# A change to a kernel

A Trainium2 kernel in Tile. Each change is traced through the code before it is run; then its result is given, and at the end why.

## The inputs

From the reference program:

~~~python
D_MODEL = 2048
BATCH = 1
SEQ = 256
DEPTH = 1
CHUNK = 64
HEAD_DIM = 128
MIX_WIDTH = D_MODEL
N_HEADS_FOX = MIX_WIDTH // (2 * HEAD_DIM)
N_HEADS_SB = MIX_WIDTH // (2 * HEAD_DIM)
WIDTH_FOX = N_HEADS_FOX * HEAD_DIM
WIDTH_SB = N_HEADS_SB * HEAD_DIM
IN_COLS = 3 * WIDTH_FOX + N_HEADS_FOX + 3 * WIDTH_SB
D_FF = ((8 * D_MODEL // 3 + 255) // 256) * 256
CONV_WIDTH = 3
Q_BLOCK = 128
EPS = 1e-6
kernel_name = "fox_stickbreak_hybrid_convffn"
_drawn_inputs = setup_inputs
def setup_inputs(seed: int = 0) -> dict:
    key = jax.random.key(seed)
    ks = jax.random.split(key, 14)
    nrm = jax.random.normal
    f32 = jnp.float32
    return {
        "x": nrm(ks[0], (BATCH, SEQ, D_MODEL), f32),
        "attn_norm": 1.0 + 0.02 * nrm(ks[1], (DEPTH, D_MODEL), f32),
        "w_in": nrm(ks[2], (DEPTH, D_MODEL, IN_COLS), f32) * D_MODEL ** -0.5,
        "b_forget": 3.0 + 0.5 * nrm(ks[3], (DEPTH, N_HEADS_FOX), f32),
        "q_norm": 1.0 + 0.02 * nrm(ks[4], (DEPTH, HEAD_DIM), f32),
        "k_norm": 1.0 + 0.02 * nrm(ks[5], (DEPTH, HEAD_DIM), f32),
        "out_norm_fox": 1.0 + 0.02 * nrm(ks[6], (DEPTH, WIDTH_FOX), f32),
        "out_norm_sb": 1.0 + 0.02 * nrm(ks[7], (DEPTH, WIDTH_SB), f32),
        "w_out": nrm(ks[8], (DEPTH, MIX_WIDTH, D_MODEL), f32) * MIX_WIDTH ** -0.5,
        "ffn_norm": 1.0 + 0.02 * nrm(ks[9], (DEPTH, D_MODEL), f32),
        "w_up": nrm(ks[10], (DEPTH, D_MODEL, 2 * D_FF), f32) * D_MODEL ** -0.5,
        "conv_w": nrm(ks[11], (DEPTH, CONV_WIDTH, 2 * D_FF), f32) * CONV_WIDTH ** -0.5,
        "conv_b": 0.02 * nrm(ks[12], (DEPTH, 2 * D_FF), f32),
        "w_down": nrm(ks[13], (DEPTH, D_FF, D_MODEL), f32) * D_FF ** -0.5,
    }
def setup_inputs(seed=0):
    import zlib
    import numpy as np
    out = dict(_drawn_inputs(seed))
    spreads = {}
    factors = {'q_norm': 6.291,
     'k_norm': 5.396,
     'out_norm_fox': 5.074,
     'out_norm_sb': 5.313,
     'ffn_norm': 4.844,
     'conv_b': 5.169}
    for name, (base, spread) in spreads.items():
        noise = np.random.default_rng([zlib.crc32(name.encode()), seed]).standard_normal(out[name].shape)
        drawn = base * np.exp(spread * noise) if base else spread * noise
        out[name] = __import__('jax').numpy.asarray(drawn.astype(out[name].dtype))
    for name, factor in factors.items():
        out[name] = (out[name] * factor).astype(out[name].dtype)
    return out
~~~

## The kernel

This version passes the check below. Lines that stand in the diff are not repeated here, as marked.

~~~python
# ... lines 1 to 3 stand in the diff
from concourse import mybir
from concourse._compat import with_exitstack
F32 = mybir.dt.float32
F32R = mybir.dt.float32r
AF = mybir.ActivationFunctionType
ALU = mybir.AluOpType
AX = mybir.AxisListType
P = 128
D = 2048
S = 256
NT = S // P
KT = D // P
HD = 128
NH = 8
WF = NH * HD
IN_COLS = 6 * WF + NH
DFF = 5632
NFT = DFF // P
# ... lines 22 to 30 stand in the diff
def hybrid_layer(
    ctx: ExitStack,
    tc: tile.TileContext,
    x: bass.AP,
    attn_norm: bass.AP,
    w_in: bass.AP,
    b_forget: bass.AP,
    q_norm: bass.AP,
    k_norm: bass.AP,
    out_norm_fox: bass.AP,
    out_norm_sb: bass.AP,
    w_out: bass.AP,
    ffn_norm: bass.AP,
    w_up: bass.AP,
    conv_w: bass.AP,
    conv_b: bass.AP,
    w_down: bass.AP,
    cst: bass.AP,
    out: bass.AP,
):
    nc = tc.nc
    act, dve = nc.scalar, nc.vector
    act.preload_act_table_set("natural_log_exp_and_others")
    xf = x.rearrange("b s d -> (b s) d")
    of = out.rearrange("b s d -> (b s) d")
    wi, wo, wu, wd = w_in[0], w_out[0], w_up[0], w_down[0]
    const = ctx.enter_context(tc.tile_pool(name="const", bufs=1))
    wpool = ctx.enter_context(tc.tile_pool(name="wpool", bufs=3))
    big = ctx.enter_context(tc.tile_pool(name="big", bufs=1))
    small = ctx.enter_context(tc.tile_pool(name="small", bufs=4))
    psa = ctx.enter_context(tc.tile_pool(name="psa", bufs=4, space=bass.MemoryType.PSUM))
# ... lines 62 to 97 stand in the diff
        u = small.tile([P, n], F32, name="rs_u", tag=f"rs_u{n}")
        dve.tensor_scalar(a, ss, scale, EPS, op0=ALU.mult, op1=ALU.add)
        act.activation(y, a, AF.Ln)
        act.activation(y, y, AF.Exp, scale=-0.5)
        dve.tensor_tensor(u, a, y, op=ALU.mult)
        dve.tensor_tensor(u, u, y, op=ALU.mult)
# ... lines 104 to 146 stand in the diff
        lo = wpool.tile([P, 2048], F32R, name="w_lo", tag="w_lo", bufs=2)
        n = a * b
        r3 = raw[:, :n].rearrange("p (a b) -> p a b", a=a)
        with tc.high_priority(offset=AHEAD):
            nc.sync.dma_start(r3, src)
            act.copy(hi[:, :n], raw[:, :n])
            dve.tensor_tensor(lo[:, :n], raw[:, :n], f32(hi[:, :n]), op=ALU.subtract)
        return (
            hi[:, :n].rearrange("p (a b) -> p a b", a=a),
            lo[:, :n].rearrange("p (a b) -> p a b", a=a),
# ... lines 157 to 167 stand in the diff
                lh = lhs(k + i)
                for t in range(NT):
                    lhi = lh[:, 0, t * P : (t + 1) * P]
                    llo = lh[:, 1, t * P : (t + 1) * P]
                    o = acc[t][:, :cols]
                    nc.tensor.matmul(o, lhi, hi[:, i, :], start=first, stop=False)
# ... lines 174 to 256 stand in the diff
            o = oT[group * NH + h]
            act.activation(o[:, 0, :], po, AF.Identity, scale=g[:, h : h + 1])
            dve.scalar_tensor_tensor(
                o[:, 1, :], po, g[:, h : h + 1], f32(o[:, 0, :]), op0=ALU.mult, op1=ALU.subtract
            )
            if h == 0:
                act.activation(ssq[group], po, AF.Square)
            else:
# ... lines 265 to 282 stand in the diff
            l = small.tile([P, NT], F32, name="l", tag="l")
            pr = tmp.tile([P, 3, P], F32, name="pr", tag="pr")
            p0, p1 = pr[:, 0, :], pr[:, 1:3, :].rearrange("p a b -> p (a b)")
            act.activation(p0, s0, AF.Exp, bias=nm[:, 0:1], accum_out=l[:, 0:1])
            act.activation(p1, s1, AF.Exp, bias=nm[:, 1:2], accum_out=l[:, 1:2])
            rl = small.tile([P, NT], F32, name="rl", tag="rl")
# ... lines 289 to 317 stand in the diff
            ps = psb.tile([P, 3, P], F32, name="ps_z", tag="s")
            z0, z1 = ps[:, 0:2, :].rearrange("p a b -> p (a b)"), ps[:, 2, :]
            zz = ps.rearrange("p a b -> p (a b)")
            mm = nc.tensor.matmul
            mm(z0, k[:, :P], q, start=True, stop=False)
            mm(z1, k[:, P:], q[:, P:], start=False, stop=False)
            mm(ps[:, 0, :], identR, maskS, start=False, stop=False)
            mm(z1, identR, maskS, start=False, stop=True)
            e = tmp.tile([P, 3 * P], F32, name="e", tag="pr")
# ... lines 327 to 390 stand in the diff
    for u in up:
        dve.memset(u[:, 0:2], 0.0)
    n_up = 0
    def convolved(ps, f):
        nonlocal n_up
        u = up[n_up % nu]
        n_up += 1
        t2 = ff.tile([P, S], F32, name="t2", tag="t2", bufs=3)
        act.copy(t2, ps[:, S:])
        dve.tensor_tensor(t2, ps[:, :S], t2, op=ALU.add)
        dve.tensor_tensor(u[:, 2:], t2, R, op=ALU.mult)
        a = ff.tile([P, S], F32, name="cv", tag="cv", bufs=6)
        act.activation(
            a, u[:, 2:], AF.Identity, scale=ccol[:, 2, f : f + 1], bias=ccol[:, 3, f : f + 1]
        )
        for w in range(2):
            dve.scalar_tensor_tensor(
# ... lines 408 to 434 stand in the diff
        for f in range(f_lo, f_hi, 2):
            gate = up_pair(f)
            val = up_pair(NFT + f)
            for j in range(2):
                sg = ff.tile([P, S], F32, name="sg", tag="sg")
                act.activation(sg, gate[j], AF.Silu)
                dve.tensor_tensor(sg, sg, val[j], op=ALU.mult)
                g2 = ff.tile([P, 2, S], F32R, name="g2", tag="g2", bufs=24)
                act.copy(g2[:, 0, :], sg)
                dve.tensor_tensor(g2[:, 1, :], sg, f32(g2[:, 0, :]), op=ALU.subtract)
                gT[f + j] = g2
        for c in range(4):
            acc = token_major(lambda k: gT[f_lo + k], wd, f_lo, f_hi - f_lo, 512 * c, 512)
            for t in range(NT):
                xs = xt[t][:, c * 512 : (c + 1) * 512]
                dve.tensor_tensor(xs, acc[t], xs, op=ALU.add)
                if n_part == len(FFN_PARTS) - 1:
                    nc.sync.dma_start(of[t * P : (t + 1) * P, c * 512 : (c + 1) * 512], xs)
def _constants():
    import numpy as np
    c = np.zeros((P, C_COLS), np.float32)
    i, j = np.arange(P)[:, None], np.arange(P)[None, :]
    c[:, C_ID : C_ID + P] = i == j
    c[:, C_TRI : C_TRI + P] = i <= j
    c[:, C_ONE : C_ONE + P] = 1.0
    c[:, C_NTRI : C_NTRI + P] = np.where(i >= j, -1.0, 0.0)
    c[:, C_NONE : C_NONE + P] = -1.0
# ... lines 462 to 468 stand in the diff
    r[:, R_01] = p < 16
    r[:, R_2] = np.where((p >= 16) & (p < 24), -1.0, 0.0)
    r[:, R_3] = np.where((p >= 24) & (p < 32), -1.0, 0.0)
    for h in range(NH):
        r[:, R_H + h] = (p % NH == h) & (p < 32)
    return c
_INS = [
    "x", "attn_norm", "w_in", "b_forget", "q_norm", "k_norm", "out_norm_fox", "out_norm_sb",
    "w_out", "ffn_norm", "w_up", "conv_w", "conv_b", "w_down",
]
_OUTS = [((1, S, D), "float32")]
def kernel(**inputs):
    import numpy as _np
    import concourse.bacc as _bacc
    import concourse.tile as _tile
    from concourse import mybir as _mybir
    from concourse.bass_utils import run_bass_kernel_spmd as _run
    nc = _bacc.Bacc("TRN2", target_bir_lowering=False, num_devices=1)
    given = {name: _np.ascontiguousarray(inputs[name]) for name in _INS}
    given["cst"] = _constants()
    arrays, args = {}, []
    for name, a in given.items():
        arrays[f"in_{name}_dram"] = a
        args.append(nc.dram_tensor(f"in_{name}_dram", a.shape, _mybir.dt.from_np(a.dtype), kind="ExternalInput").ap())
    for i, (shape, dtype) in enumerate(_OUTS):
        dt = _mybir.dt.from_np(_np.dtype(dtype))
        args.append(nc.dram_tensor(f"out_{i}_dram", shape, dt, kind="ExternalOutput").ap())
    with _tile.TileContext(nc) as tc:
        hybrid_layer(tc, *args)
    r = _run(nc, [arrays], core_ids=[0])
    got = tuple(r.results[0][f"out_{i}_dram"] for i in range(len(_OUTS)))
    return got[0]
~~~

## The check

Each version is built for the chip and then run in the instruction-level simulator with its race detector on. The run must end, and the outputs must be finite and agree with the reference within bounds. A version can fail by a data race, a semaphore race, a deadlock, NaN or inf, wrong values, a read of memory that it has not written, or a refusal by the build. The simulator fills memory that was never written with NaN and refuses most reads of bytes that still belong to an earlier tile. Tile gives a tile its slot at its first write; tiles of one tag take their slots in the order in which the code first writes them, while other ready work may be reordered; a deadlock over slots is found when the kernel is built. The race detector takes semaphore waits and drains, with what follows from them, as order. Queue order serves between TensorE's matmuls and transposes, except in the row-tile case below; on another engine it does not order a compute instruction's write after an earlier compute instruction's read, whatever the distance. It also counts as data races, when nothing orders them, two engines on one PSUM bank and 32-partition quadrant, reads included; two matmuls from different row tiles of one tiling mode into one bank and quadrant; and two Pool instructions in which different Q7 cores both read or both write the same 16 partitions, the cores being counted from each operand's start partition. A wait on an engine's compute instruction covers its earlier compute instructions. Most reads of SBUF or PSUM bytes last written under another tensor's name are refused, padding included.

## Change 1, to the kernel above

~~~diff
--- before.py
+++ after.py
@@ -1,3 +1,4 @@
+from collections import deque
 from contextlib import ExitStack
 import concourse.bass as bass
 import concourse.tile as tile
@@ -22,9 +23,12 @@
 EPS = 1e-6
 BIG = -1.0e30
 QSCALE = HD ** -0.5
-C_ID, C_TRI, C_ONE, C_NTRI, C_NONE, C_MF, C_MS, C_ROW = (P * i for i in range(8))
+C_ID, C_TRI, C_ONE = (P * i for i in range(3))
+C_ROW = 3 * P
 R_A, R_B, R_C, R_01, R_2, R_3, R_H = 0, 1, 2, 3, 4, 5, 6
-C_COLS = C_ROW + R_H + NH
+C_MF = C_ROW + R_H + NH
+C_MS, C_NTRI, C_NONE = (C_MF + P * i for i in range(1, 4))
+C_COLS = C_MF + 4 * P
 AHEAD = 200
 FFN_PARTS = [(0, 16), (16, 32), (32, 44)]
 @with_exitstack
@@ -62,36 +66,33 @@
     psb = ctx.enter_context(tc.tile_pool(name="psb", bufs=2, space=bass.MemoryType.PSUM))
     def f32(t):
         return t.bitcast(F32)
-    cs = const.tile([P, C_COLS], F32, name="cs")
-    nc.scalar.dma_start(cs[:, :P], cst[:, :P])
-    xt = [big.tile([P, D], F32, name=f"xt{t}") for t in range(NT)]
-    for c in range(4):
-        for t in range(NT):
-            nc.sync.dma_start(
-                xt[t][:, c * 512 : (c + 1) * 512],
-                xf[t * P : (t + 1) * P, c * 512 : (c + 1) * 512],
-            )
+    NC2 = 2 * NFT
+    cs = const.tile([P, C_MF], F32, name="cs")
     prow = const.tile([50, P], F32, name="prow")
-    for r, (src, n) in enumerate(
-        ((attn_norm, KT), (ffn_norm, KT), (out_norm_fox, NH), (out_norm_sb, NH), (q_norm, 1), (k_norm, 1))
-    ):
-        r0 = (0, KT, 2 * KT, 2 * KT + NH, 2 * KT + 2 * NH, 2 * KT + 2 * NH + 1)[r]
-        nc.scalar.dma_start(prow[r0 : r0 + n, :], src[0].rearrange("(n p) -> n p", p=P))
-    nc.scalar.dma_start(cs[:, P:], cst[:, P:])
+    crow = const.tile([NC2, 4, P], F32, name="crow")
     bf = const.tile([P, NH], F32, name="bf")
-    nc.scalar.dma_start(bf, b_forget.to_broadcast([P, NH]))
-    NC2 = 2 * NFT
-    crow = const.tile([NC2, 4, P], F32, name="crow")
-    nc.scalar.dma_start(crow[:, :3, :], conv_w[0].rearrange("w (n p) -> n w p", p=P))
-    nc.scalar.dma_start(crow[:, 3, :], conv_b[0].rearrange("(n p) -> n p", p=P))
+    x2 = big.tile([P, NT, D], F32, name="x2")
+    xt = [x2[:, t, :] for t in range(NT)]
+    nc.sync.dma_start(cs[:, :P], cst[:, :P])
+    nc.sync.dma_start(prow[:KT, :], attn_norm[0].rearrange("(n p) -> n p", p=P))
     ident = cs[:, C_ID : C_ID + P]
     tri = cs[:, C_TRI : C_TRI + P]
     tri_one = cs[:, C_TRI : C_TRI + 2 * P]
     ones = cs[:, C_ONE : C_ONE + P]
-    ntri = cs[:, C_NTRI : C_NTRI + P]
-    none = cs[:, C_NONE : C_NONE + P]
     def row(i):
         return cs[:, C_ROW + i : C_ROW + i + 1]
+    def load_parameters(masks):
+        r0 = KT
+        for src, n in (
+            (ffn_norm, KT), (out_norm_fox, NH), (out_norm_sb, NH), (q_norm, 1), (k_norm, 1)
+        ):
+            nc.scalar.dma_start(prow[r0 : r0 + n, :], src[0].rearrange("(n p) -> n p", p=P))
+            r0 += n
+        nc.scalar.dma_start(cs[:, P:], cst[:, P:C_MF])
+        nc.scalar.dma_start(masks, cst[:, C_MF:])
+        nc.scalar.dma_start(bf, b_forget.to_broadcast([P, NH]))
+        nc.scalar.dma_start(crow[:, :3, :], conv_w[0].rearrange("w (n p) -> n w p", p=P))
+        nc.scalar.dma_start(crow[:, 3, :], conv_b[0].rearrange("(n p) -> n p", p=P))
     def rsqrt(out_, ss, scale, n):
         a = small.tile([P, n], F32, name="rs_a", tag=f"rs_a{n}")
         y = small.tile([P, n], F32, name="rs_y", tag=f"rs_y{n}")
@@ -104,43 +105,58 @@
         dve.tensor_scalar(u, u, -0.5, 1.5, op0=ALU.mult, op1=ALU.add)
         dve.tensor_tensor(out_, y, u, op=ALU.mult)
     pcol = const.tile([P, 50], F32, name="pcol")
-    pp = psb.tile([P, 512], F32, name="pp", tag="t")
-    nc.tensor.transpose(pp[:, :50], prow, ident[:50, :50])
-    dve.tensor_copy(pcol, pp[:, :50])
-    g_attn, g_ffn = pcol[:, 0:KT], pcol[:, KT : 2 * KT]
+    ga = const.tile([P, KT], F32, name="ga")
+    g_ffn = pcol[:, KT : 2 * KT]
     g_fox, g_sb = pcol[:, 2 * KT : 2 * KT + NH], pcol[:, 2 * KT + NH : 2 * KT + 2 * NH]
     g_q, g_k = pcol[:, 48:49], pcol[:, 49:50]
+    def columns(dst, rows, n):
+        pp = psb.tile([P, 512], F32, name="pp", tag="t")
+        nc.tensor.transpose(pp[:, :n], rows, ident[:n, :n])
+        dve.tensor_copy(dst, pp[:, :n])
     hT = big.tile([P, KT, 2, S], F32R, name="hT")
-    def transposed_split(src, c, g):
-        for k2 in range(2):
-            ps = psb.tile([P, 2, S], F32, name="ps_x", tag="t")
-            for j in range(2):
-                k = 4 * c + 2 * k2 + j
-                for t in range(NT):
-                    nc.tensor.transpose(
-                        ps[:, j, t * P : (t + 1) * P], src[t][:, k * P : (k + 1) * P], ident
-                    )
-            for j in range(2):
-                k = 4 * c + 2 * k2 + j
-                act.activation(hT[:, k, 0, :], ps[:, j, :], AF.Identity, scale=g[:, k : k + 1])
-                dve.scalar_tensor_tensor(
-                    hT[:, k, 1, :], ps[:, j, :], g[:, k : k + 1], f32(hT[:, k, 0, :]),
-                    op0=ALU.mult, op1=ALU.subtract,
+    def transposed_split(k, g):
+        ps = psb.tile([P, 2, S], F32, name="ps_x", tag="t")
+        for j in range(2):
+            for t in range(NT):
+                nc.tensor.transpose(
+                    ps[:, j, t * P : (t + 1) * P], xt[t][:, (k + j) * P : (k + j + 1) * P], ident
                 )
-    for c in range(4):
-        transposed_split(xt, c, g_attn)
-    def sums_of_squares(src, ss, c):
+        for j in range(2):
+            i = k + j
+            act.activation(hT[:, i, 0, :], ps[:, j, :], AF.Identity, scale=g[:, i : i + 1])
+            dve.scalar_tensor_tensor(
+                hT[:, i, 1, :], ps[:, j, :], g[:, i : i + 1], f32(hT[:, i, 0, :]),
+                op0=ALU.mult, op1=ALU.subtract,
+            )
+    def sums_of_squares(ss, c):
         for t in range(NT):
-            junk = small.tile([P, 512], F32, name="junk", tag="junk", bufs=1)
-            act.activation(junk, src[t][:, c * 512 : (c + 1) * 512], AF.Square, accum_out=ss[:, t, c : c + 1])
-    ss1 = const.tile([P, NT, 4], F32, name="ss1")
-    for c in range(4):
-        sums_of_squares(xt, ss1, c)
-    rstd1 = const.tile([P, NT], F32, name="rstd1")
-    ssum = small.tile([P, NT], F32, name="ssum", tag="ssum")
-    dve.tensor_reduce(ssum, ss1, axis=AX.X, op=ALU.add)
-    rsqrt(rstd1, ssum, 1.0 / D, NT)
-    ccol = const.tile([P, 4, NC2], F32, name="ccol")
+            junk = tmp.tile([P, 512], F32, name="junk", tag="raw", bufs=4)
+            act.activation(junk, xt[t][:, c * 512 : (c + 1) * 512], AF.Square, accum_out=ss[:, t, c : c + 1])
+    def token_factors(ss, n):
+        rstd = const.tile([P, NT], F32, name=f"rstd{n}")
+        ssum = small.tile([P, NT], F32, name="ssum", tag="ssum")
+        dve.tensor_reduce(ssum, ss, axis=AX.X, op=ALU.add)
+        rsqrt(rstd, ssum, 1.0 / D, NT)
+        dg = []
+        for t in range(NT):
+            dg.append(small.tile([P, P], F32, name="dg", tag="dg", bufs=2))
+            dve.tensor_scalar(dg[t], ident, rstd[:, t : t + 1], None, op0=ALU.mult)
+        return rstd, dg
+    def in_every_partition(dg, n):
+        R = const.tile([P, S], F32, name=f"R{n}")
+        pr = psb.tile([P, S], F32, name="pr", tag="t")
+        for t in range(NT):
+            nc.tensor.matmul(pr[:, t * P : (t + 1) * P], ones, dg[t], start=t == 0, stop=t == NT - 1)
+        dve.tensor_copy(R, pr)
+        return R
+    waiting = deque()
+    def step():
+        for g in list(waiting)[:2]:
+            if next(g, g) is g:
+                waiting.remove(g)
+    def finish():
+        while waiting:
+            step()
     def weights(src, a, b):
         raw = wpool.tile([P, 2048], F32, name="w_raw", tag="w_raw")
         hi = wpool.tile([P, 2048], F32R, name="w_hi", tag="w_hi", bufs=2)
@@ -157,11 +173,12 @@
         )
     def rows_of(w, k0, n, c0, cols):
         return w[k0 * P : (k0 + n) * P, c0 : c0 + cols].rearrange("(k p) c -> p k c", p=P)
-    def token_major(lhs, w, k0, nk, c0, cols):
+    def token_major(lhs, w, k0, nk, c0, cols, pieces=None, before=None):
         acc = [psa.tile([P, 512], F32, name=f"acc{t}", tag="acc") for t in range(NT)]
         k = 0
-        while k < nk:
-            n = min(4, nk - k)
+        for n in pieces or [4] * (nk // 4):
+            if before:
+                before(k, n)
             hi, lo = weights(rows_of(w, k0 + k, n, c0, cols), n, cols)
             for i in range(n):
                 first, last = k + i == 0, k + i == nk - 1
@@ -174,83 +191,63 @@
                     nc.tensor.matmul(o, lhi, lo[:, i, :], start=False, stop=False)
                     nc.tensor.matmul(o, llo, hi[:, i, :], start=False, stop=last)
             k += n
+            step()
+        return acc
+    n_acc = 0
+    def feature_major(w, c0):
+        nonlocal n_acc
+        acc = []
+        for j in range(2):
+            pool, tag = (psa, "acc") if n_acc % 3 else (psb, "s")
+            acc.append(pool.tile([P, 512], F32, name="pu", tag=tag))
+        n_acc += 1
+        for kh in range(2):
+            hi, lo = weights(rows_of(w, 8 * kh, 8, c0, 2 * P), 8, 2 * P)
+            for i in range(8):
+                k = 8 * kh + i
+                for j in range(2):
+                    fs = slice(j * P, (j + 1) * P)
+                    nc.tensor.matmul(
+                        acc[j], hi[:, i, fs], hT[:, k].rearrange("p a b -> p (a b)"),
+                        start=k == 0, stop=False,
+                    )
+                    nc.tensor.matmul(
+                        acc[j][:, S:], lo[:, i, fs], hT[:, k, 0, :], start=False, stop=k == KT - 1
+                    )
+            step()
         return acc
     with ExitStack() as actx:
         at = actx.enter_context(tc.tile_pool(name="at", bufs=1))
         tmp = actx.enter_context(tc.tile_pool(name="tmp", bufs=2))
-        identR = at.tile([P, P], F32R, name="identR")
-        maskF = at.tile([P, P], F32R, name="maskF")
-        maskS = at.tile([P, P], F32R, name="maskS")
-        dve.tensor_copy(identR, ident)
-        dve.tensor_copy(maskF, cs[:, C_MF : C_MF + P])
-        dve.tensor_copy(maskS, cs[:, C_MS : C_MS + P])
-        def project(c0, cols):
-            return token_major(lambda k: hT[:, k], wi, 0, KT, c0, cols)
+        def project(c0, cols, **kw):
+            return token_major(lambda k: hT[:, k], wi, 0, KT, c0, cols, **kw)
         def scaled(dst, ps, t):
             act.activation(dst, ps, AF.Identity, scale=rstd1[:, t : t + 1])
-        vA = at.tile([P, NT, WF], F32, name="vA")
-        lf = at.tile([P, NT, NH], F32, name="lf")
-        for j in range(3):
-            acc = project(2 * WF + 344 * j, 344)
-            n = 344 if j < 2 else 336
-            for t in range(NT):
-                scaled(vA[:, t, 344 * j : 344 * j + n], acc[t][:, :n], t)
-                if j == 2:
-                    dve.scalar_tensor_tensor(
-                        lf[:, t, :], acc[t][:, 336:344], rstd1[:, t : t + 1], bf,
-                        op0=ALU.mult, op1=ALU.add,
-                    )
-        la = tmp.tile([P, NT, NH], F32, name="la", tag="la")
-        act.activation(la, lf, AF.Abs)
-        act.activation(la, la, AF.Exp, scale=-1.0)
-        act.activation(la, la, AF.Ln, bias=1.0)
-        dve.scalar_tensor_tensor(lf, lf, 0.0, la, op0=ALU.min, op1=ALU.subtract)
-        lrep = tmp.tile([P, NT, 16, NH], F32, name="lrep", tag="t1", bufs=3)
-        for t in range(NT):
-            dve.tensor_copy(lrep[:, t], lf[:, t, :].unsqueeze(1).to_broadcast([P, 16, NH]))
-        pc = psb.tile([P, 512], F32, name="pc", tag="t")
-        l0 = lrep[:, 0].rearrange("p a b -> p (a b)")
-        l1 = lrep[:, 1].rearrange("p a b -> p (a b)")
-        nc.tensor.matmul(pc[:, :S], l0, tri_one, start=True, stop=False)
-        nc.tensor.matmul(pc[:, P:S], l1, tri, start=False, stop=True)
-        chi = at.tile([P, S], F32R, name="chi")
-        clo = tmp.tile([P, S], F32, name="clo", tag="t1", bufs=3)
-        act.copy(chi, pc[:, :S])
-        dve.tensor_tensor(clo, pc[:, :S], f32(chi), op=ALU.subtract)
-        cL = at.tile([P, S], F32R, name="cL")
-        cR = at.tile([P, S], F32, name="cR")
-        ct = tmp.tile([P, S], F32, name="ct", tag="t1", bufs=3)
-        dve.tensor_scalar(ct, clo, row(R_B), row(R_C), op0=ALU.mult, op1=ALU.add)
-        dve.scalar_tensor_tensor(cL, f32(chi), row(R_A), ct, op0=ALU.mult, op1=ALU.add)
-        ct2 = tmp.tile([P, S], F32, name="ct2", tag="t1", bufs=3)
-        dve.tensor_scalar(ct2, clo, row(R_3), row(R_01), op0=ALU.mult, op1=ALU.add)
-        dve.scalar_tensor_tensor(cR, f32(chi), row(R_2), ct2, op0=ALU.mult, op1=ALU.add)
         def to_heads(dst, rows, t, scale):
             ps = psb.tile([P, 4, P], F32, name="ps_h", tag="t")
             for h in range(4):
                 nc.tensor.transpose(ps[:, h, :], rows[:, h * HD : (h + 1) * HD], ident)
             act.activation(dst[:, :, t * P : (t + 1) * P], ps, AF.Identity, scale=scale)
-        gq = const.tile([P, 1], F32, name="gq")
-        dve.tensor_scalar(gq, g_q, QSCALE, None, op0=ALU.mult)
-        def fox_rows(c0, g, name):
-            dst = at.tile([P, 4, S], F32, name=name, tag="qk", bufs=4)
-            acc = project(c0, 512)
-            for t in range(NT):
-                raw = tmp.tile([P, 512], F32, name="raw", tag="raw", bufs=3)
+        def fox_rows(acc, dst, g):
+            rows = []
+            for t in range(NT):
+                raw = tmp.tile([P, 512], F32, name="raw", tag="raw", bufs=4)
                 scaled(raw, acc[t], t)
-                sq = tmp.tile([P, 512], F32, name="sq", tag="raw", bufs=3)
+                rows.append(raw)
+            for t in range(NT):
+                raw = rows[t]
+                r3 = raw.rearrange("p (h d) -> p h d", h=4)
+                sq = tmp.tile([P, 512], F32, name="sq", tag="raw", bufs=4)
                 dve.tensor_tensor(sq, raw, raw, op=ALU.mult)
                 ss = small.tile([P, 4], F32, name="ss", tag="ss")
                 dve.tensor_reduce(ss, sq.rearrange("p (h d) -> p h d", h=4), axis=AX.X, op=ALU.add)
                 r = small.tile([P, 4], F32, name="r", tag="r")
                 rsqrt(r, ss, 1.0 / HD, 4)
-                nrm = tmp.tile([P, 512], F32, name="nrm", tag="raw", bufs=3)
-                dve.tensor_tensor(
-                    nrm.rearrange("p (h d) -> p h d", h=4), raw.rearrange("p (h d) -> p h d", h=4),
-                    r.unsqueeze(2).to_broadcast([P, 4, HD]), op=ALU.mult,
-                )
-                to_heads(dst, nrm, t, g)
-            return dst
+                dve.tensor_tensor(r3, r3, r.unsqueeze(2).to_broadcast([P, 4, HD]), op=ALU.mult)
+            yield
+            for t in range(NT):
+                to_heads(dst, rows[t], t, g)
+                yield
         oT = [at.tile([P, 2, S], F32R, name=f"oT{h}") for h in range(2 * NH)]
         ssq = [at.tile([P, S], F32, name=f"ssq{i}") for i in range(2)]
         def attended(po, h, g, group):
@@ -265,18 +262,88 @@
                 sq = tmp.tile([P, S], F32, name="osq", tag="t1", bufs=3)
                 act.activation(sq, po, AF.Square)
                 dve.tensor_tensor(ssq[group], ssq[group], sq, op=ALU.add)
-        def fox_head(h, qT, kT):
+        xp = xf.rearrange("(t p) d -> p t d", p=P)
+        def opening(k, n):
+            nc.sync.dma_start(x2[:, :, k * P : (k + n) * P], xp[:, :, k * P : (k + n) * P])
+            if k == 0:
+                columns(ga, prow[:KT, :], KT)
+            for j in range(k, k + n, 2):
+                transposed_split(j, ga)
+        acc_q0 = project(0, 512, pieces=(2, 2, 4, 4, 4), before=opening)
+        masks = tmp.tile([P, 4 * P], F32, name="masks", tag="raw", bufs=4)
+        load_parameters(masks)
+        ss1 = const.tile([P, NT, 4], F32, name="ss1")
+        for c in range(4):
+            sums_of_squares(ss1, c)
+        rstd1, dg1 = token_factors(ss1, 1)
+        columns(pcol, prow, 50)
+        identR = at.tile([P, P], F32R, name="identR")
+        masksR = at.tile([P, 4 * P], F32R, name="masksR")
+        dve.tensor_copy(identR, ident)
+        dve.tensor_copy(masksR, masks)
+        maskF, maskS, ntri = masksR[:, :P], masksR[:, P : 2 * P], masksR[:, 2 * P :]
+        gq = const.tile([P, 1], F32, name="gq")
+        dve.tensor_scalar(gq, g_q, QSCALE, None, op0=ALU.mult)
+        def heads_tile(name):
+            return at.tile([P, 4, S], F32, name=name, tag="qk", bufs=4)
+        qT0 = heads_tile("qA0")
+        waiting.append(fox_rows(acc_q0, qT0, gq))
+        step()
+        vA = at.tile([P, NT, WF], F32, name="vA")
+        lf = at.tile([P, NT, NH], F32, name="lf")
+        for j in range(3):
+            acc = project(2 * WF + 344 * j, 344)
+            n = 344 if j < 2 else 336
+            for t in range(NT):
+                scaled(vA[:, t, 344 * j : 344 * j + n], acc[t][:, :n], t)
+                if j == 2:
+                    dve.scalar_tensor_tensor(
+                        lf[:, t, :], acc[t][:, 336:344], rstd1[:, t : t + 1], bf,
+                        op0=ALU.mult, op1=ALU.add,
+                    )
+        chi = at.tile([P, S], F32R, name="chi")
+        cL = at.tile([P, S], F32R, name="cL")
+        cR = at.tile([P, S], F32, name="cR")
+        def gates():
+            la = tmp.tile([P, NT, NH], F32, name="la", tag="la")
+            act.activation(la, lf, AF.Abs)
+            act.activation(la, la, AF.Exp, scale=-1.0)
+            act.activation(la, la, AF.Ln, bias=1.0)
+            dve.scalar_tensor_tensor(lf, lf, 0.0, la, op0=ALU.min, op1=ALU.subtract)
+            lrep = tmp.tile([P, NT, 16, NH], F32, name="lrep", tag="t1", bufs=3)
+            for t in range(NT):
+                dve.tensor_copy(lrep[:, t], lf[:, t, :].unsqueeze(1).to_broadcast([P, 16, NH]))
+            yield
+            pc = psb.tile([P, 512], F32, name="pc", tag="t")
+            l0 = lrep[:, 0].rearrange("p a b -> p (a b)")
+            l1 = lrep[:, 1].rearrange("p a b -> p (a b)")
+            nc.tensor.matmul(pc[:, :S], l0, tri_one, start=True, stop=False)
+            nc.tensor.matmul(pc[:, P:S], l1, tri, start=False, stop=True)
+            clo = tmp.tile([P, S], F32, name="clo", tag="t1", bufs=3)
+            act.copy(chi, pc[:, :S])
+            dve.tensor_tensor(clo, pc[:, :S], f32(chi), op=ALU.subtract)
+            ct = tmp.tile([P, S], F32, name="ct", tag="t1", bufs=3)
+            dve.tensor_scalar(ct, clo, row(R_B), row(R_C), op0=ALU.mult, op1=ALU.add)
+            dve.scalar_tensor_tensor(cL, f32(chi), row(R_A), ct, op0=ALU.mult, op1=ALU.add)
+            ct2 = tmp.tile([P, S], F32, name="ct2", tag="t1", bufs=3)
+            dve.tensor_scalar(ct2, clo, row(R_3), row(R_01), op0=ALU.mult, op1=ALU.add)
+            dve.scalar_tensor_tensor(cR, f32(chi), row(R_2), ct2, op0=ALU.mult, op1=ALU.add)
+        waiting.append(gates())
+        step()
+        def fox_head(h, qT, kT, first):
+            while any(g in waiting for g in first):
+                yield
             ps = psb.tile([P, 3, P], F32, name="ps_s", tag="s")
             q, k = qT[:, h % 4, :], kT[:, h % 4, :]
             cRh = tmp.tile([P, S], F32R, name="cRh", tag="t1", bufs=3)
             dve.tensor_scalar(cRh, cR, row(R_H + h), None, op0=ALU.mult)
             s0, s1 = ps[:, 0, :], ps[:, 1:3, :].rearrange("p a b -> p (a b)")
             nc.tensor.matmul(s0, q[:, :P], k[:, :P], start=True, stop=False)
+            nc.tensor.matmul(s1, q[:, P:], k, start=False, stop=False)
+            nc.tensor.matmul(s0, identR, maskF, start=False, stop=False)
+            nc.tensor.matmul(ps[:, 2, :], identR, maskF, start=False, stop=False)
             nc.tensor.matmul(s0, cL[:, :P], cRh[:, :P], start=False, stop=False)
-            nc.tensor.matmul(s0, identR, maskF, start=False, stop=False)
-            nc.tensor.matmul(s1, q[:, P:], k, start=False, stop=False)
-            nc.tensor.matmul(s1, cL[:, P:], cRh, start=False, stop=False)
-            nc.tensor.matmul(ps[:, 2, :], identR, maskF, start=False, stop=True)
+            nc.tensor.matmul(s1, cL[:, P:], cRh, start=False, stop=True)
             nm = small.tile([P, NT], F32, name="nm", tag="nm")
             dve.tensor_reduce(nm[:, 0:1], s0, axis=AX.X, op=ALU.max, negate=True)
             dve.tensor_reduce(nm[:, 1:2], s1, axis=AX.X, op=ALU.max, negate=True)
@@ -289,29 +356,44 @@
             dve.reciprocal(rl, l)
             dve.tensor_scalar(p0, p0, rl[:, 0:1], None, op0=ALU.mult)
             dve.tensor_scalar(p1, p1, rl[:, 1:2], None, op0=ALU.mult)
+            yield
             pt = psb.tile([P, 3, P], F32, name="ps_p", tag="s")
             for i in range(3):
                 nc.tensor.transpose(pt[:, i, :], pr[:, i, :], ident)
             pT = tmp.tile([P, 3, P], F32, name="pT", tag="pT")
             act.copy(pT, pt)
+            yield
             po = psb.tile([P, S], F32, name="ps_o", tag="t")
             hs = slice(h * HD, (h + 1) * HD)
             nc.tensor.matmul(po, vA[:, 0, hs], pT[:, 0:2, :].rearrange("p a b -> p (a b)"), start=True, stop=False)
             nc.tensor.matmul(po[:, P:], vA[:, 1, hs], pT[:, 2, :], start=False, stop=True)
             attended(po, h, g_fox, 0)
         for half in range(2):
-            qT = fox_rows(512 * half, gq, f"qA{half}")
-            kT = fox_rows(WF + 512 * half, g_k, f"kA{half}")
+            if half:
+                qT = heads_tile("qA1")
+                waiting.append(fox_rows(project(512, 512), qT, gq))
+                step()
+            else:
+                qT = qT0
+            kT = heads_tile(f"kA{half}")
+            waiting.append(fox_rows(project(WF + 512 * half, 512), kT, g_k))
+            step()
+            first = list(waiting)
             for h in range(4 * half, 4 * half + 4):
-                fox_head(h, qT, kT)
+                waiting.append(fox_head(h, qT, kT, first))
         B0 = 3 * WF + NH
-        def sb_rows(c0, scale, name):
-            dst = at.tile([P, 4, S], F32, name=name, tag="qk", bufs=4)
-            acc = project(c0, 512)
-            for t in range(NT):
-                raw = tmp.tile([P, 512], F32, name="raw", tag="raw", bufs=3)
-                scaled(raw, acc[t], t)
-                to_heads(dst, raw, t, scale)
+        R1 = in_every_partition(dg1, 1)
+        R1q = const.tile([P, S], F32, name="R1q")
+        dve.tensor_scalar(R1q, R1, QSCALE, None, op0=ALU.mult)
+        def sb_heads(c0, scale, name):
+            dst = heads_tile(name)
+            for i in range(0, 4, 2):
+                acc = feature_major(wi, c0 + i * P)
+                for j in range(2):
+                    t2 = tmp.tile([P, S], F32, name="t2", tag="t1", bufs=3)
+                    act.copy(t2, acc[j][:, S:])
+                    dve.tensor_tensor(t2, acc[j][:, :S], t2, op=ALU.add)
+                    dve.tensor_tensor(dst[:, i + j, :], t2, scale, op=ALU.mult)
             return dst
         def sb_head(h, qT, kT, v):
             q, k = qT[:, h % 4, :], kT[:, h % 4, :]
@@ -327,64 +409,69 @@
             act.activation(e, zz, AF.Abs)
             act.activation(e, e, AF.Exp, scale=-1.0)
             act.activation(e, e, AF.Ln, bias=1.0)
-            sp = tmp.tile([P, 3, P], F32, name="sp", tag="sp")
-            dve.scalar_tensor_tensor(
-                sp.rearrange("p a b -> p (a b)"), zz, 0.0, e, op0=ALU.max, op1=ALU.add
-            )
-            mm(z0, ntri, sp[:, 0:2, :].rearrange("p a b -> p (a b)"), start=False, stop=False, skip_group_check=True)
-            mm(ps[:, 1, :], none, sp[:, 2, :], start=False, stop=False, skip_group_check=True)
-            mm(z1, ntri, sp[:, 2, :], start=False, stop=True, skip_group_check=True)
+            sp = tmp.tile([P, 3 * P], F32, name="sp", tag="sp", bufs=1)
+            dve.scalar_tensor_tensor(sp, zz, 0.0, e, op0=ALU.max, op1=ALU.add)
+            sps = tmp.tile([P, 2, 3 * P], F32R, name="sps", tag="sps")
+            act.copy(sps[:, 0, :], sp)
+            dve.tensor_tensor(sps[:, 1, :], sp, f32(sps[:, 0, :]), op=ALU.subtract)
+            yield
+            for i in range(2):
+                s = sps[:, i, :]
+                mm(z0, ntri[:, :P], s[:, : 2 * P], start=False, stop=False, skip_group_check=True)
+                mm(ps[:, 1, :], ntri[:, P:], s[:, 2 * P :], start=False, stop=False, skip_group_check=True)
+                mm(z1, ntri[:, :P], s[:, 2 * P :], start=False, stop=i == 1, skip_group_check=True)
             w = tmp.tile([P, 3, P], F32, name="w", tag="pT")
             act.activation(w, ps, AF.Exp)
+            yield
             po = psb.tile([P, S], F32, name="ps_o", tag="t")
             hs = slice((h % 4) * HD, (h % 4 + 1) * HD)
             mm(po, v[:, 0, hs], w[:, 0:2, :].rearrange("p a b -> p (a b)"), start=True, stop=False)
             mm(po[:, P:], v[:, 1, hs], w[:, 2, :], start=False, stop=True)
             attended(po, h, g_sb, 1)
         for half in range(2):
-            qT = sb_rows(B0 + 512 * half, QSCALE, f"qB{half}")
-            kT = sb_rows(B0 + WF + 512 * half, 1.0, f"kB{half}")
-            v = at.tile([P, NT, 512], F32, name=f"vB{half}", tag="vB", bufs=2)
+            qT = sb_heads(B0 + 512 * half, R1q, f"qB{half}")
+            kT = sb_heads(B0 + WF + 512 * half, R1, f"kB{half}")
+            v = at.tile([P, NT, 512], F32, name=f"vB{half}", tag="vB", bufs=1)
             acc = project(B0 + 2 * WF + 512 * half, 512)
             for t in range(NT):
                 scaled(v[:, t, :], acc[t], t)
             for h in range(4 * half, 4 * half + 4):
-                sb_head(h, qT, kT, v)
+                waiting.append(sb_head(h, qT, kT, v))
         ss2 = const.tile([P, NT, 4], F32, name="ss2")
+        def next_rows(c):
+            for k in range(4 * c, 4 * c + 4, 2):
+                transposed_split(k, g_ffn)
+            yield
         for group in range(2):
             rg = const.tile([P, NT], F32, name=f"rg{group}")
-            pg = psb.tile([P, NT], F32, name="pg", tag="t")
-            for t in range(NT):
-                nc.tensor.matmul(
-                    pg[:, t : t + 1], ssq[group][:, t * P : (t + 1) * P], ones[:, 0:1],
-                    start=t == 0, stop=t == NT - 1,
-                )
-            rsqrt(rg, pg, 1.0 / WF, NT)
+            if group == 1:
+                finish()
             for c in range(4):
                 acc = token_major(lambda k: oT[group * NH + k], wo, group * NH, NH, 512 * c, 512)
+                if c == 0:
+                    pg = psb.tile([P, NT], F32, name="pg", tag="t")
+                    for t in range(NT):
+                        nc.tensor.matmul(
+                            pg[:, t : t + 1], ssq[group][:, t * P : (t + 1) * P], ones[:, 0:1],
+                            start=t == 0, stop=t == NT - 1,
+                        )
+                    rsqrt(rg, pg, 1.0 / WF, NT)
                 for t in range(NT):
                     xs = xt[t][:, c * 512 : (c + 1) * 512]
                     dve.scalar_tensor_tensor(
                         xs, acc[t], rg[:, t : t + 1], xs, op0=ALU.mult, op1=ALU.add
                     )
                 if group == 1:
-                    transposed_split(xt, c, g_ffn)
-                    sums_of_squares(xt, ss2, c)
-    rstd2 = const.tile([P, NT], F32, name="rstd2")
-    ssum2 = small.tile([P, NT], F32, name="ssum2", tag="ssum")
-    dve.tensor_reduce(ssum2, ss2, axis=AX.X, op=ALU.add)
-    rsqrt(rstd2, ssum2, 1.0 / D, NT)
-    R = const.tile([P, S], F32, name="R")
-    pr2 = psb.tile([P, S], F32, name="pr2", tag="t")
-    for t in range(NT):
-        dg = small.tile([P, P], F32, name="dg", tag="dg", bufs=2)
-        dve.tensor_scalar(dg, ident, rstd2[:, t : t + 1], None, op0=ALU.mult)
-        nc.tensor.matmul(pr2[:, t * P : (t + 1) * P], ones, dg, start=t == 0, stop=t == NT - 1)
-    dve.tensor_copy(R, pr2)
-    for i in range(4):
-        pc = psb.tile([P, 512], F32, name="pcc", tag="t")
-        nc.tensor.transpose(pc[:, :NC2], crow[:, i, :], ident[:NC2, :NC2])
-        dve.tensor_copy(ccol[:, i, :], pc[:, :NC2])
+                    sums_of_squares(ss2, c)
+                    waiting.append(next_rows(c))
+    rstd2, dg2 = token_factors(ss2, 2)
+    ccol = const.tile([P, 4, NC2], F32, name="ccol")
+    R = None
+    def convolution_parameters():
+        for i in range(4):
+            pc = psb.tile([P, 512], F32, name="pcc", tag="t")
+            nc.tensor.transpose(pc[:, :NC2], crow[:, i, :], ident[:NC2, :NC2])
+            dve.tensor_copy(ccol[:, i, :], pc[:, :NC2])
     ff = ctx.enter_context(tc.tile_pool(name="ff", bufs=2))
     nu = 6
     up = [ff.tile([P, 2 + S], F32, name=f"up{i}") for i in range(nu)]
@@ -408,27 +495,12 @@
                 a, u[:, w : w + S], ccol[:, w, f : f + 1], a, op0=ALU.mult, op1=ALU.add
             )
         return a
-    n_acc = 0
     def up_pair(f0):
-        nonlocal n_acc
-        acc = []
-        for j in range(2):
-            pool, tag = (psa, "acc") if n_acc % 3 else (psb, "s")
-            acc.append(pool.tile([P, 512], F32, name="pu", tag=tag))
-        n_acc += 1
-        for kh in range(2):
-            hi, lo = weights(rows_of(wu, 8 * kh, 8, f0 * P, 2 * P), 8, 2 * P)
-            for i in range(8):
-                k = 8 * kh + i
-                for j in range(2):
-                    fs = slice(j * P, (j + 1) * P)
-                    nc.tensor.matmul(
-                        acc[j], hi[:, i, fs], hT[:, k].rearrange("p a b -> p (a b)"),
-                        start=k == 0, stop=False,
-                    )
-                    nc.tensor.matmul(
-                        acc[j][:, S:], lo[:, i, fs], hT[:, k, 0, :], start=False, stop=k == KT - 1
-                    )
+        nonlocal R
+        acc = feature_major(wu, f0 * P)
+        if R is None:
+            R = in_every_partition(dg2, 2)
+            convolution_parameters()
         return [convolved(acc[j], f0 + j) for j in range(2)]
     gT = {}
     for n_part, (f_lo, f_hi) in enumerate(FFN_PARTS):
@@ -462,7 +534,7 @@
     c[:, C_MF : C_MF + P] = np.where(j > i, BIG, 0.0)
     c[:, C_MS : C_MS + P] = np.where(i >= j, BIG, 0.0)
     p = np.arange(P)
-    r = c[:, C_ROW:]
+    r = c[:, C_ROW:C_MF]
     r[:, R_A] = p < 8
     r[:, R_B] = (p >= 8) & (p < 16)
     r[:, R_C] = (p >= 16) & (p < 32)
~~~

### Trace

**Step 1. The hunks in order.**
- Imports and constants: `deque` is added. `C_MF` becomes 384+14 = 398, with MF, MS, NTRI and NONE behind it.
- Loads: `cs` shrinks to 398 columns, `x2` replaces two x tiles, and `load_parameters` loads the masks into a tile of tag `raw`.
- Helpers: `columns`, `transposed_split(k, g)`, `sums_of_squares` (junk in tag `raw`), `token_factors`, `in_every_partition`, and the queue `waiting` with `step` and `finish`.
- `token_major` and the new `feature_major` call `step()` after each weight piece. `feature_major` takes banks from `psa` "acc" or `psb` "s".
- `fox_rows`, `gates`, `fox_head`, `sb_head` and `next_rows` become generators.
- sb q/k come from `sb_heads`, with `t2` in `tmp` tag "t1". ntri becomes F32R and `sp` becomes F32R hi/lo. `vB` and `sp` have bufs=1.
- Output projection: `pg` moves after the first accumulation. In the FFN, R and ccol are made after the first `feature_major`.
- `_constants`: `r = c[:, C_ROW:C_MF]`.

**Step 2. Constants.** Columns are ID 0, TRI 128, ONE 256, ROW 384..397, MF 398, MS 526, NTRI 654, NONE 782, total 910. `cst[:, C_MF:]` is 512 wide, as is `masks`. `ntri[:, :P]` is NTRI and `ntri[:, P:]` is NONE. `tri_one` is columns 128..383. `row(R_H+7)` is column 397, inside `cs`. All match.

**Step 3. Is `prow` or `cs` read before it is written?** The first `columns(ga, prow[:KT, :], KT)` reads rows 0..15 and ident, both loaded by the sync DMAs above it. `columns(pcol, prow, 50)` follows `load_parameters`, which fills rows 16..49 (16+8+8+1+1 = 34). Closed.

**Step 4. SBUF sum, in bytes.**
- wpool 24576+16384+16384 = 57344; big 16384+32768 = 49152.
- at: 512+2048+32768+2048+8192+64+3072+16384+4096 = 69184.
- tmp: raw 8192, la 128, t1 3072, pr 3072, pT 3072, sp 1536, sps 6144 = 25216.
- const about 9184; small about 2560 with 32-byte padding.

The total is 212640. The Trainium skill's SBUF page leaves about 208 KiB, which is 212992, so it fits narrowly. PSUM is 4 + 2 + 2 = 8 banks.

**Step 5. Can tag `raw` stall at the masks?** `masks` holds one of four slots while eight junk tiles pass. Its reader, `dve.tensor_copy(masksR, masks)`, needs only the DMA, so it can be placed while junk waits. Closed.

**Step 6. The queue by hand.** `step` advances the first two entries of a snapshot.
- F0 (q, half 0) ends during the v projections. `gates` ends in the first step of the kA0 projection. F1 starts, with H0..H3 behind it.
- Project q1: s1 F1 t0; s2 F1 t1; s3 F1 ends and H0 runs part 1; s4 H0 part 2, H1 part 1. F2 is appended. s5 H0 part 3, H1 part 2.
- Project k1: s6 H1 ends, H2 part 1; s7 H2 part 2, H3 part 1; s8 H2 ends, H3 part 2; s9 H3 ends, F2 part 1. F3 is appended. s10 F2 t0, F3 part 1.

The four `psa` slots hold q1 and k1 together, with no third claimant before s9. H4..H7 are queued with `first` = [F2, F3].

**Step 7. `raw` with F2 and F3 overlapping.** F2's second raw is read by `to_heads`, emitted in s11. F3's raws and squares precede it in code, but that transpose waits on none of them, so it can be placed early. No cycle.

**Step 8. `sb_heads` in half 0.** `pool, tag = (psa, "acc") if n_acc % 3 else (psb, "s")` puts calls 0, 3 and 6 on the two "s" banks. Each call has two steps before its evacuation.
- Call 0 (s): s11 F2 t1, F3 t0; s12 F2 ends, F3 t1. Of the PSUM tags these use only "t". The `t2` tiles follow freely.
- Call 1 (psa): s13 F3 ends, H4 part 1; s14 H4 part 2, H5 part 1.
- Call 2 (psa): s15 H4 ends, H5 part 2; s16 H5 ends, H6 part 1.
- Call 3 (s): the kh=0 matmuls first write pu0 and pu1. s17: H6 part 2, H7 part 1. After kh=1, s18: H6 part 3, H7 part 2. Only then come `act.copy(t2, acc[j][:, S:])` and the additions.

**Step 9. Can call 3 finish?** Tag "s" has two slots and is first written in the order ps_s(H6), pu0, pu1, pt(H6). `pt = psb.tile([P, 3, P], ... tag="s")` therefore needs a slot of pu0 or pu1. Either frees only after its last reader in `sb_heads`, the chain starting with `act.copy(t2, ...)`.

That `t2` has tag "t1", and so does `sq = tmp.tile([P, S], F32, name="osq", tag="t1", bufs=3)` in `attended`. For h=6 the else branch runs in s18, before the evacuation of call 3. The order in "t1" is cRh(H7), osq(H6), t2, so t2 may not be first written before osq(H6).

osq(H6) reads `po`; `po` reads `pT`; `act.copy(pT, pt)` reads pt(H6); and pt(H6) waits for a pu slot. The ring is pt(H6) → pu0/pu1 release → t2 → osq(H6) → po → pT → pt(H6).

**Step 10. Does reordering break the ring?** The kh=1 matmuls can move ahead, since they need only weights and `hT`. That completes pu's values but not its release. A third t1 slot does not help, because the order within the tag binds rather than the number of free slots. pt(H6) cannot precede pu0 or pu1 in "s", because their kh=0 matmuls stand before s17. Every edge is a slot, tag-order or data edge, and no engine timing enters.

**Step 11. Remaining places.** Call 6: ps_z of S2 and S3 hold "s", and their second parts need no new "s" slot, so pu waits and then proceeds. `vB1` with bufs=1 is written after S0..S3 have ended. In `sb_head` the F32R pair `sps` with F32R `ntri` is consistent. `z0` starts the bank once and every later matmul has `start=False`. The dg1 tiles are read before dg2 is written. In the FFN, `finish()` ran only at group 1, yet `next_rows` is drained by later steps: rows c=0..2 during following projections, and c=3 in the first `step()` of `feature_major`. That step comes after kh=0, which reads k 0..7, while kh=1 reads hT 12..15 after the write. This order holds.

**Step 12. Weighing.** Values, space and initialisation close. The slot ring at call 3 is independent of schedule and is met when slots are assigned, before any simulation. The forecast is a deadlock found at build.

Verdict before the run: it deadlocks (chance of passing: 10 in 100).

### Result

The version deadlocked.

~~~text
DeadlockException: Deadlock detected!
Tile ps_p_1860 (needed by I-1861, InstMatmult from kernel.py::362) is waiting for a slot of tag 's' of pool 'psb' (bufs=2); all of that tag's slots are held by pu_1820, pu_1821.
Tile w_hi_2460 (needed by I-2463, InstTensorCopy from kernel.py::168) is waiting for a slot of tag 'w_hi' (without tag= or offset=, a tile's tag is its name) of pool 'wpool' (bufs=2); all of that tag's slots are held by w_hi_2342, w_hi_2396.
Tile w_raw_2576 (needed by I-2579, InstDMACopy from kernel.py::167) is waiting for a slot of tag 'w_raw' (without tag= or offset=, a tile's tag is its name) of pool 'wpool' (bufs=3); all of that tag's slots are held by w_raw_2459, w_raw_2497, w_raw_2546.
If the tiles on a line above must be live at the same time, raise bufs= for their tag or give some of them another tag.
  line 568, in kernel: with _tile.TileContext(nc) as tc:
~~~

## Trying a fix

Step 9 found this ring: `ps_p_1860` is pt(H6), and `pu_1820` and `pu_1821` are the accumulators of call 3. The `w_hi` and `w_raw` lines are weights queued behind it. Accumulators must leave tag `s` to the heads while `waiting` holds any, which also covers call 6.

~~~diff
--- before.py
+++ after.py
@@ -199,5 +199,5 @@
         acc = []
         for j in range(2):
-            pool, tag = (psa, "acc") if n_acc % 3 else (psb, "s")
+            pool, tag = (psa, "acc") if waiting or n_acc % 3 else (psb, "s")
             acc.append(pool.tile([P, 512], F32, name="pu", tag=tag))
         n_acc += 1
~~~

Calls 0, 3 and 6 now use `psa`. F2 and F3 empty its four banks in s9 and s10, and each later call releases its two before the next but one. Counted in code order, tag `s` then has at most two live tiles, `raw` at most four and `t1` at most three. No space is added. The narrow SBUF total and faults in values or races that the build error hid remain the risk. Chance of passing: 85 in 100.

The patched version passed the check.

The pass confirms that tag `s` was the fault and that space, values and the other tags hold in the simulator; the patched version was not run on a chip. The patch cures the fault for the check. It gives up the `psb` pair for calls 0, 3 and 6 and leaves the FFN's bank choice as the change set it. The patch is wider than the ring in call 3. By step 8 `t` is the only PSUM tag used while call 0 holds its banks, so that call did not have to move, and no run tested call 6 alone, so its part of the patch is not proven needed.

## Why change 1 failed

By the check's rule, tiles of one tag are first written in code order. A slot frees only after the last use of its tile. The message names the held "s" slots; the "t1" edge comes from the code. Before the change each head ran whole inside its own call, and `up_pair` evacuated its pair with no `step()` between the first write and the evacuation, so no head's tile came between.

On a chip. The build stops while the instructions are being ordered, so no program exists and nothing reaches a chip.

The trace in hindsight. Steps 8 and 9 decided it and hold: step 8 places H6's second part in s17, after kh=0 of call 3, and step 9 gives the ring through "t1". The result agrees with step 10 that reordering does not open it. The patched version differs only in the bank choice, so its pass also supports what steps 4, 5, 7 and 11 closed: space, the `raw` slots, `vB` with one buffer and the late `next_rows`. For call 6 it says nothing of how step 11's wait would have ended, since that pair no longer uses "s".

To carry over. When queued generators are advanced between a tile's first write and its last read, list per tag the tiles that those steps first write. Check that none needs the held slot while that last read depends on it, be it through data or, as here, through a scratch tile that stands behind one of the generator's tiles in a shared tag.
